# A change to a kernel

A Trainium2 kernel in Tile. Each change is traced through the code before it is run; then its result is given, and at the end why.

## The inputs

From the reference program:

~~~python
D_MODEL = 2048
BATCH = 1
SEQ = 256
DEPTH = 2
N_A = DEPTH // 2
N_B = DEPTH - N_A
N_HEADS = 16
HEAD_DIM = D_MODEL // N_HEADS
CONV_WIDTH = 3
D_FF = 4 * D_MODEL
BLOCK_Q = 128
NORM_EPS = 1e-6
kernel_name = "yoco_shortconv_stickbreaking_sandwich"
_drawn_inputs = setup_inputs
def setup_inputs(seed: int = 0) -> dict:
    key = jax.random.key(seed)
    ks = jax.random.split(key, 16)
    D = D_MODEL
    f32 = jnp.float32
    def nrm(k, shape, fan_in):
        return jax.random.normal(k, shape, f32) * (fan_in ** -0.5)
    def gain(k, shape):
        return 1.0 + 0.02 * jax.random.normal(k, shape, f32)
    return {
        "x": jax.random.normal(ks[0], (BATCH, SEQ, D), f32),
        "a_w_in": nrm(ks[1], (N_A, D, 3 * D), D),
        "a_conv_w": nrm(ks[2], (N_A, CONV_WIDTH, D), CONV_WIDTH),
        "a_w_out": nrm(ks[3], (N_A, D, D), D),
        "kv_norm_g": gain(ks[4], (D,)),
        "w_kv": nrm(ks[5], (D, 2 * D), D),
        "b_w_q": nrm(ks[6], (N_B, D, D), D),
        "b_w_o": nrm(ks[7], (N_B, D, D), D),
        "mix_pre_g": gain(ks[8], (DEPTH, D)),
        "mix_post_g": gain(ks[9], (DEPTH, D)),
        "mlp_pre_g": gain(ks[10], (DEPTH, D)),
        "mlp_post_g": gain(ks[11], (DEPTH, D)),
        "mlp_w_up": nrm(ks[12], (DEPTH, D, D_FF), D),
        "mlp_w_down": nrm(ks[13], (DEPTH, D_FF, D), D_FF),
    }
def setup_inputs(seed=0):
    import zlib
    import numpy as np
    out = dict(_drawn_inputs(seed))
    spreads = {}
    factors = {'kv_norm_g': 17.354, 'mix_post_g': 2.961, 'mlp_pre_g': 3.238, 'mlp_post_g': 3.686}
    for name, (base, spread) in spreads.items():
        noise = np.random.default_rng([zlib.crc32(name.encode()), seed]).standard_normal(out[name].shape)
        drawn = base * np.exp(spread * noise) if base else spread * noise
        out[name] = __import__('jax').numpy.asarray(drawn.astype(out[name].dtype))
    for name, factor in factors.items():
        out[name] = (out[name] * factor).astype(out[name].dtype)
    return out
~~~

## The kernel

This version passes the check below. Parts that the changes do not touch are left out, as marked.

~~~python
from heapq import heappop, heappush
import numpy as np
import concourse.bass as bass
import concourse.tile as tile
from concourse import mybir
from concourse._compat import with_exitstack
F32 = mybir.dt.float32
F32R = mybir.dt.float32r
AF = mybir.ActivationFunctionType
ALU = mybir.AluOpType
P = 128
D = 2048
T = 256
NB = T // P
KD = D // P
FF = 4 * D
NH = 16
EPS = 1e-6
LEAD = 6
CH = 8
CW = CH * P
HALF = CW // 2
EDGE = 4
OUT_EDGE = 6
LEAD_UP = 6
ALONE = 8
RING = 7
RAW = 5
AHEAD = 4
CALM = 12
UNIT = 1.36
TURNS = ((4.0, 5.5, 13.8, 19.5), (3.4, 6.0, 14.8, 21.0))
ROUNDS = (7.2, 15.4)
KV_FIRST = 1.3
KV_TURNS = ((6.0, 14.0, 19.0), (4.6, 7.4, 15.5, 20.5))
KV_LATE = (10.1, 12.5, 23.0)
SQUARES = 0.5
TILE_HIGH = 0.227
TILE_LOW = 0.12
FIRST = 2
WARM = 8
LATER = 7
STEPS = 8
NF = FF // STEPS // P
UP_BANK = 2
DOWN_BANKS = {(0, 0): 3, (0, 1): 4, (1, 0): 5, (1, 1): UP_BANK, 1: 6, 5: 7, 6: 0, 7: 1}
LAST_BANKS = [[6, 7], [0, 1]]
SEVEN = [((0, 1, 2, 3),) * 2] * (STEPS - 1) + [((0,), ())]
ORDER = ((0, 1, 2, 3), (1, 2, 3, 0))
IN_N = [j * KD + i for i in range(KD) for j in range(3)]
def lead_then_rows(ns, lead):
    return [(k, n) for k in range(KD) for n in ns[:lead]] + [(k, n) for n in ns[lead:] for k in range(KD)]
IN_LEAD = [(k, n) for k in range(KD) for n in IN_N[:LEAD]]
IN_TILES = IN_N[LEAD : 3 * KD // 2] + [2 * KD + i for i in range(KD // 2, KD)]
IN_UNITS = [("tile", i) for i in range(4)]
IN_UNITS += [unit for i in range(KD) for unit in (("pair", i), ("tile", 4 + i))]
IN_UNITS += [("tile", i) for i in range(4 + KD, len(IN_TILES))]
IN_AT = {unit: KD * LEAD // CH + 2 * i for i, unit in enumerate(IN_UNITS)}
IN_BANKS = [0, 1, 7] + [6] * (KD + 1) + [0, 1, 2, 0, 1, 3]
IN_PAIR_BANKS = {1: 0, (0, 0): 1, (0, 1): 2, 5: 3, 6: 4, 7: 5, (1, 0): 7}
TURN_BANKS = ((4, 5), (6, 7))
UP_FIRST = lead_then_rows(list(range(NF)), LEAD_UP)
UP_ORDER = lead_then_rows(list(range(NF)), 0)
def band_of(e, h):
    return 1 - (h + e) % 2
def step_chunks(e):
    return [
        (kind, c)
        for h in range(2) for i, m in enumerate(ORDER[h])
        for kind, c in [("up", 8 * h + 2 * i + t) for t in range(2)]
        + [("dn", band_of(e, h) * 8 + 2 * m + t) for t in range(2)]
    ]
G_KV, G_MIX1, G_C0, G_C1, G_C2 = range(5)
B_POST0, B_MLP0, B_MPOST0, B_POST1, B_MLP1, B_MPOST1 = range(6)
@with_exitstack
def trunk(ctx, tc, x, xT, vecs, rows, ws, out):
    nc = tc.nc
    ctx.enter_context(tc.manual_schedule(engines={mybir.EngineType.PE}))
    const = ctx.enter_context(tc.tile_pool(name="const", bufs=1))
    stat = ctx.enter_context(tc.tile_pool(name="stat", bufs=8))
    res = ctx.enter_context(tc.tile_pool(name="res", bufs=8))
    stream_x = ctx.enter_context(tc.tile_pool(name="h", bufs=NB))
    act = ctx.enter_context(tc.tile_pool(name="act", bufs=8))
    wpool = ctx.enter_context(tc.tile_pool(name="w", bufs=RAW))
    wsplit = ctx.enter_context(tc.tile_pool(name="ws", bufs=RING))
    psum = ctx.enter_context(tc.tile_pool(name="ps", bufs=1, space=bass.MemoryType.PSUM))
    gv = const.tile([P, 5, KD], F32, name="gv")
    def g(i, k):
        return gv[:, i, k : k + 1]
    ones = const.tile([P, P], F32, name="ones")
    nc.vector.memset(ones[:], 1.0)
    eps = const.tile([P, 1], F32, name="eps")
    nc.vector.memset(eps[:], EPS)
    def selected(pool, name, pattern, op, multiplier):
        t = pool.tile([P, P], F32, name=name)
        nc.gpsimd.affine_select(
            out=t[:], in_=ones[:], pattern=[[pattern, P]], compare_op=op,
            fill=0.0, base=0, channel_multiplier=multiplier,
        )
        return t
    ident = selected(const, "ident", 1, ALU.is_equal, -1)
    nc.scalar.preload_act_table_set("sqrt_and_others")
    def bank(i, name):
        return psum.tile([P, 512], F32, tag=f"b{i}", name=name)
    stream = []
    class Weights:
        def __init__(self, ap, gains=None):
            self.ap, self.gains = ap, gains
            self.base = len(stream)
            stream.extend((self, c) for c in range(ap.shape[0]))
    raw, parts, early = {}, {}, {}
# ... lines 112 to 115 left out
    def load_one():
        i = count["loaded"]
        if i >= len(stream):
            return
        w, c = stream[i]
        t = wpool.tile([P, CW], F32, tag="raw", name=f"raw{i}")
        n = HALF if i < FIRST else CW
        for a in range(0, CW, n):
            last_load[0] = nc.sync.dma_start(t[:, a : a + n], w.ap[c, :, a : a + n])
        raw[i] = t
        count["loaded"] += 1
    def pieces_of(i):
        w, c = stream[i]
        gains = w.gains(c) if w.gains else [None] * (4 if i < FIRST else 1)
        n = CW // len(gains)
        return [(slice(j * n, (j + 1) * n), gain) for j, gain in enumerate(gains)]
    def high_parts(i):
        while count["loaded"] <= i:
            load_one()
        hi = wsplit.tile([P, CW], F32R, tag="hi", name=f"whi{i}")
        lo = wsplit.tile([P, CW], F32R, tag="lo", name=f"wlo{i}")
        for j, (at, gain) in enumerate(pieces_of(i)):
            rounded = nc.scalar.activation(
                hi[:, at], raw[i][:, at], AF.Copy, scale=1.0 if gain is None else gain
            )
            if j < 2:
                early[i] = rounded
            if not count["apart"]:
                low_part(hi, lo, raw[i], at, gain)
        parts[i] = hi, lo
    def low_part(hi, lo, t, at, gain):
        if gain is None:
            nc.vector.tensor_tensor(lo[:, at], t[:, at], hi[:, at].bitcast(F32), op=ALU.subtract)
        else:
            nc.vector.scalar_tensor_tensor(
                lo[:, at], t[:, at], gain, hi[:, at].bitcast(F32), op0=ALU.mult, op1=ALU.subtract
            )
    def low_parts(until=None):
        while lows and (until is None or lows[0] <= until):
            i = lows.pop(0)
            for at, gain in pieces_of(i):
                low_part(*parts[i], raw[i], at, gain)
            raw.pop(i)
            load_one()
            if until is None:
                break
    def split_seven(i):
        while count["loaded"] <= i + 1:
            load_one()
        a, b = raw.pop(i), raw.pop(i + 1)
        sums = sevens[i].tile([P, 4, HALF], F32, tag="gpre", name="sums", bufs=1)
        t1, t2, t3, t4 = (sums[:, j, :] for j in range(4))
# ... lines 168 to 171 left out
        for name, src in (("a", b11), ("b", b[:]), ("t", sums[:, 0:2, :]), ("u", sums[:, 2:4, :])):
            n = 1 if name == "a" else 2
            src = src if n == 1 or name == "b" else src.rearrange("p a b -> p (a b)")
            hi = wsplit.tile([P, CW], F32R, tag="hi", name=f"whi{i}{name}")
            lo = wsplit.tile([P, CW], F32R, tag="lo", name=f"wlo{i}{name}")
            at = slice(0, n * HALF)
            nc.scalar.activation(hi[:, at], src, AF.Copy)
            low_part(hi, lo, src, at, None)
            factors += [(hi[:, j * HALF : (j + 1) * HALF], lo[:, j * HALF : (j + 1) * HALF]) for j in range(n)]
# ... lines 181 to 184 left out
    def split_one():
        i = count["split"]
        if i in sevens:
            split_seven(i)
            return
        high_parts(i)
        count["split"] += 1
        if count["apart"]:
            lows.append(i)
        else:
            raw.pop(i)
            load_one()
    def chunk(i, low=True):
        while count["split"] <= min(i + (AHEAD if i >= CALM else 2), len(stream) - 1, max(i, count["limit"])):
            split_one()
        if low:
            low_parts(i)
        return parts[i]
    def operand(name):
        return act.tile([P, 4, 2, NB, P], F32R, tag="x4", name=name)
    def part_of(xs, k, b, i):
        return xs[k // 4][:, k % 4, i, b, :]
    def split_tile(xs, k, src):
        hi, lo = xs[k // 4][:, k % 4, 0, :, :], xs[k // 4][:, k % 4, 1, :, :]
        src = src.rearrange("p (b t) -> p b t", b=NB)
        nc.scalar.activation(hi, src, AF.Copy)
        nc.vector.tensor_tensor(lo, src, hi.bitcast(F32), op=ALU.subtract)
    def transposed(src, to):
        for j in range(4):
            nc.tensor.transpose(to[:, j * P : (j + 1) * P], src[:, j * P : (j + 1) * P], ident[:])
        return to[:].rearrange("p (k t) -> p k t", k=4)
    def four_sums(to, a11, a21, a12, a22):
        s1, s2, s3, s4 = to
        for t, v, w, op in (
            (s1, a21, a22, ALU.add), (s2, s1, a11, ALU.subtract), (s3, a11, a21, ALU.subtract), (s4, a12, s2, ALU.subtract),
        ):
            nc.vector.tensor_tensor(t, v, w, op=op)
    def seven_products(x, sums, factors):
        b11, b21, b22, t1, t2, t3, t4 = factors
        s1, s2, s3, s4 = sums
        return (
            (1, x[0][0], b11), ((0, 0), x[1][0], b21), ((0, 1), s4, b22), (5, s1, t1), (6, s2, t2), (7, s3, t3),
            ((1, 0), x[1][1], t4),
        )
    def operand_from(src, x4, b, to):
        t = transposed(src, to)
        hi, lo = x4[:, :, 0, b, :], x4[:, :, 1, b, :]
        rounded = nc.scalar.activation(hi, t, AF.Copy)
        nc.vector.tensor_tensor(lo, t, hi.bitcast(F32), op=ALU.subtract)
        return rounded
    clock = {"us": 0.0, "seq": 0}
    due = []
    def at(delay, fn):
        heappush(due, (clock["us"] + delay, clock["seq"], fn))
        clock["seq"] += 1
    def spent(us):
        clock["us"] += us
        while due and due[0][0] <= clock["us"]:
            heappop(due)[2]()
    def allow(n):
        count["limit"] += n
        while count["split"] <= count["limit"]:
            split_one()
    class Group:
        def __init__(self, first, n, xs, banks, evict, ks=1):
            self.first, self.n, self.xs, self.banks, self.evict, self.ks = first, n, xs, banks, evict, ks
            self.ps = {}
            self.start = None
        def half(self, b, c, i):
            hi, lo = chunk(self.first + i)
            if (b, c) not in self.ps:
                self.ps[b, c] = bank(self.banks[b][c], f"acc{b}{c}")
            ps = self.ps[b, c]
            for k in range(self.ks):
                a = (k if self.ks == 2 else c) * HALF
                a = slice(a, a + HALF)
                xh, xl = (part_of(self.xs, i * self.ks + k, b, j) for j in range(2))
                nc.tensor.matmul(ps[:], xh, hi[:, a], start=i == 0 and k == 0, stop=False)
                nc.tensor.matmul(ps[:], xh, lo[:, a], start=False, stop=False)
                nc.tensor.matmul(ps[:], xl, hi[:, a], start=False, stop=i == self.n - 1 and k == self.ks - 1)
        def unit(self, b, i):
            for c in range(len(self.banks[b])):
                self.half(b, c, i)
            if i == self.n - 1:
                for c in range(len(self.banks[b])):
                    self.evict(b, c, self.ps.pop((b, c)))
            spent(UNIT)
        def both(self, i):
            for b in range(NB):
                self.unit(b, i)
        def last_units(self, b, edge):
            for c in range(2):
                for i in range(self.n - edge, self.n):
                    self.half(b, c, i)
                    if i == self.n - 1:
                        self.evict(b, c, self.ps.pop((b, c)))
                    spent(UNIT / 2)
# ... lines 282 to 297 left out
    def tbank():
        turned["i"] += 1
        return bank(turned["banks"][turned["i"] % 2], "tr")
    h = [None] * NB
    def piece(t, c):
        return t[:, c * 512 : (c + 1) * 512]
    def small(tag, cols=1, bufs=8):
        return stat.tile([P, cols], F32, tag=tag, name=tag, bufs=bufs)
    def inverse_root(total, bias, scale=1.0 / D):
        r = small("rstd")
        nc.scalar.activation(r[:], total, AF.Sqrt, bias=bias, scale=scale)
        nc.vector.reciprocal(r[:], r[:])
        return r
    class Norms:
        edge = EDGE
        def __init__(self, pool, gpost, gpre=None):
            self.pool, self.gpost, self.gpre = pool, gpost, gpre
            self.ss = [small("ss", 4) for _ in range(NB)]
            self.bias = [None] * NB
            self.mg = [[None] * 4 for _ in range(NB)]
            self.x4 = [None] * 4
            self.hs = [None] * NB
            self.r = [None] * NB
            self.u = {}
        def dump(self):
            return self.pool.tile([P, 512], F32, tag="sq", name="sq", bufs=1)
        def post(self, b, c, src, to, scale=None):
# ... lines 325 to 338 left out
        def add_up(self, b):
            t = self.bias[b] = small("bias")
            with tc.high_priority():
                nc.vector.tensor_tensor(t[:], self.ss[b][:, 0:1], self.ss[b][:, 1:2], op=ALU.add)
                nc.vector.tensor_tensor(t[:], t[:], self.ss[b][:, 2:3], op=ALU.add)
                nc.vector.tensor_scalar(t[:], t[:], 1.0 / D, EPS, op0=ALU.mult, op1=ALU.add)
        def gained(self, b, c, src, to, scale=None):
            with tc.high_priority():
                if scale is None:
                    nc.vector.tensor_tensor(to, src, piece(self.gpost, c), op=ALU.mult)
                else:
                    nc.vector.scalar_tensor_tensor(
                        to, src, scale, piece(self.gpost, c), op0=ALU.mult, op1=ALU.mult
                    )
            self.mg[b][c] = to
# ... lines 354 to 373 left out
        def second(self):
            allow(3)
            self.residual(1, 0)
            self.input(1, 0)
            self.residual(1, 1)
            at(TURNS[1][0] - 0.1, lambda: self.enter(1, 0))
            at(TURNS[1][0] - 0.05, lambda: self.input(1, 1))
            at(TURNS[1][0], low_parts)
            at(TURNS[1][0], lambda: allow(1))
            at(TURNS[1][1] - 0.1, lambda: self.enter(1, 1))
# ... lines 384 to 400 left out
        def over(self):
            low_parts(1 << 30)
            count["apart"] = False
            self.order.__exit__(None, None, None)
            for b in range(NB):
                at(SQUARES, lambda b=b: self.squares(b))
        def residual(self, b, c):
            with tc.high_priority():
                nc.vector.scalar_tensor_tensor(
                    piece(h[b], c), self.mg[b][c], self.r[b][:], piece(h[b], c), op0=ALU.mult, op1=ALU.add
                )
        def input(self, b, c):
            self.u[b, c] = piece(h[b], c)
            if self.gpre is not None:
                t = self.u[b, c] = self.pool.tile([P, 6 * P], F32, tag="hg", name="hg", bufs=5)[:, :512]
                with tc.high_priority():
                    nc.vector.tensor_tensor(t, piece(h[b], c), piece(self.gpre, c), op=ALU.mult)
        def enter(self, b, c):
            if self.x4[c] is None:
                self.x4[c] = operand("u4")
            with tc.high_priority():
                self.entered = operand_from(self.u.pop((b, c)), self.x4[c], b, tbank())
            if c == 2:
                self.square(b, 2)
                allow(1)
                low_parts()
        def square(self, b, c):
            nc.scalar.activation(
                self.dump()[:], piece(h[b], c), AF.Square, accum_out=self.hs[b][:, c : c + 1]
            )
        def begin(self):
            allow(0)
            count["apart"] = True
            self.order = tc.manual_schedule(engines={mybir.EngineType.DVE, mybir.EngineType.Activation})
            self.order.__enter__()
        def squares(self, b):
            s = self.hs[b]
            with tc.issue_after(self.entered.ins), tc.high_priority():
                if s is None:
                    s = self.hs[b] = small("hs", 4)
                    for c in range(3):
                        self.square(b, c)
                self.square(b, 3)
            nc.vector.tensor_tensor(s[:, 0:2], s[:, 0:2], s[:, 2:4], op=ALU.add)
            nc.vector.tensor_tensor(s[:, 0:1], s[:, 0:1], s[:, 1:2], op=ALU.add)
            self.hs[b] = inverse_root(s[:, 0:1], eps[:])
    class KeyNorms(Norms):
        def result_square(self, b, c, src, to, scale=None):
            with tc.high_priority():
                nc.scalar.activation(
                    self.dump()[:], src, AF.Square, scale=1.0 if scale is None else scale,
                    accum_out=self.ss[b][:, c : c + 1],
                )
        def root(self, b):
            with tc.high_priority():
                self.r[b] = inverse_root(self.ss[b][:, 3:4], self.bias[b][:])
            self.residual(b, 0)
            self.input(b, 0)
        def post(self, b, c, *what):
# ... lines 460 to 471 left out
            else:
                self.gained(*self.due.pop())
                self.add_up(1)
                self.root(1)
                low_parts()
                self.due.append(what)
                at(KV_TURNS[1][0], self.second)
                for i in range(1, 4):
# ... lines 480 to 483 left out
                for i in range(NB):
                    at(KV_LATE[2], lambda i=i: self.squares(i))
        def between(self, what):
            self.enter(0, 0)
            self.result_square(*what)
            self.residual(0, 1)
            self.input(0, 1)
            allow(1)
            self.due.append(what)
        def second(self):
            self.enter(1, 0)
            allow(1)
            for what in self.due:
                self.gained(*what)
            self.residual(1, 1)
            self.input(1, 1)
        def rest(self, c):
            for b in range(NB):
                self.residual(b, c)
                self.input(b, c)
        def turn(self, b, c):
            self.enter(b, c)
            if c == 1:
                low_parts()
                allow(1)
                if b:
                    self.rest(2)
        def enter(self, b, c):
            if self.x4[c] is None:
                self.x4[c] = operand("u4")
            with tc.high_priority():
                self.entered = operand_from(self.u.pop((b, c)), self.x4[c], b, tbank())
        def over(self):
            low_parts(1 << 30)
            count["apart"] = False
            count["limit"] = 1 << 30
            self.order.__exit__(None, None, None)
    class OutNorms(Norms):
        edge = OUT_EDGE
        def begin(self):
            self.order = tc.manual_schedule(engines={mybir.EngineType.DVE, mybir.EngineType.Activation})
            self.order.__enter__()
        def post(self, b, c, src, to, scale=None):
            t = self.pool.tile([P, 6 * P], F32, tag="hg", name="mgg", bufs=5)[:, :512] if c > 1 else to
            nc.scalar.activation(
                self.dump()[:], src, AF.Square, scale=1.0 if scale is None else scale,
                accum_out=self.ss[b][:, c : c + 1],
            )
            self.gained(b, c, src, t, scale)
# ... lines 533 to 536 left out
            elif c == 3:
                self.r[b] = inverse_root(self.ss[b][:, 3:4], self.bias[b][:])
                for i in range(3):
                    self.residual(b, i, [b * i % 2])
# ... lines 541 to 543 left out
        def residual(self, b, c, queues):
            n = 512 // len(queues)
            for i, q in enumerate(queues):
                a = slice(c * 512 + i * n, c * 512 + (i + 1) * n)
                nc.vector.scalar_tensor_tensor(
                    h[b][:, a], self.mg[b][c][:, i * n : (i + 1) * n], self.r[b][:], h[b][:, a],
                    op0=ALU.mult, op1=ALU.add,
                )
                (nc.scalar if q else nc.sync).dma_start(out[b * P : (b + 1) * P, a], h[b][:, a])
    def row(pool, i, tag):
        t = pool.tile([P, D], F32, tag=tag, name=tag, bufs=1)
        nc.gpsimd.dma_start(t[:], rows[i])
        return t
    def k_gains(i, tiles):
        return lambda c: [g(i, (c * tiles + j) % KD) for j in range(tiles)]
    W = {"in": Weights(ws["in"]), "out": Weights(ws["out"])}
    def mlp_weights(i):
        for step in range(STEPS + 1):
            W["mlp", i, step] = Weights(ws[f"mlp{i}{step}"])
    mlp_weights(0)
    W["v", 0] = Weights(ws["v0"], k_gains(G_KV, 1))
    for j in range(4):
        W["k", j] = Weights(ws[f"k{j}"], k_gains(G_KV, 2))
        W["q", j] = Weights(ws[f"q{j}"], k_gains(G_MIX1, 2))
    W["v", 1] = Weights(ws["v1"], k_gains(G_KV, 1))
    W["wo"] = Weights(ws["wo"])
    mlp_weights(1)
    def result():
        return res.tile([P, 512], F32, tag="mg", name="mg")[:]
    def convolution(tmp):
        rot = {"i": -1}
        def next_bank(name):
            rot["i"] += 1
            return bank(rot["i"] % 8, name)
        def tiny(tag, name=None, bufs=3, cols=T):
            return tmp.tile([P, cols], F32, tag=tag, name=name or tag, bufs=bufs)
        hpair = {}
        def load_x(q):
            if q < KD // 2:
                hpair[q] = res.tile([P, 2 * T], F32, tag="mg", name="x")[:]
                nc.sync.dma_start(hpair[q], xT[:, KD + q * 2 * T : KD + (q + 1) * 2 * T])
        gx = tmp.tile([P, KD + 2 * T], F32, tag="gx", name="gx", bufs=1)
        nc.sync.dma_start(gx[:], xT[:, : KD + 2 * T])
        hpair[0] = gx[:, KD:]
        for q in (1, 2):
            load_one()
            load_one()
            load_x(q)
        nc.sync.dma_start(gv[:], vecs.rearrange("p (g k) -> p g k", g=5))
        at_lead = {kn: i for i, kn in enumerate(IN_LEAD)}
        u = [operand("u4") for _ in range(4)]
        acc = tmp.tile([P, 2 * T], F32, tag="acc", name="acc", bufs=1)
        warm = bank(7, "warm")
        for _ in range(WARM):
            nc.tensor.matmul(warm[:, :P], ones[:], ones[:], start=True, stop=True)
        def mm(tiles, at, parts=(0, 1)):
            for part in parts:
                for ps, k, n in tiles:
                    i = at(k, n)
                    w = chunk(i // CH)[part][:, i % CH * P : (i % CH + 1) * P]
                    xs = u[k // 4][:, k % 4].rearrange("p a b t -> p (a b t)")
                    cols = T if part else 2 * T
                    nc.tensor.matmul(
                        ps[:, :cols], w, xs[:, :cols], start=k == 0 and part == parts[0],
                        stop=k == KD - 1 and part == parts[1], skip_group_check=parts[0] == 1,
                    )
        def combined(ps):
            b = tiny("half")
            nc.scalar.activation(b[:], ps[:, T:], AF.Copy)
            s = tiny("sum", bufs=LEAD + 2)
            nc.vector.tensor_tensor(s[:], ps[:, :T], b[:], op=ALU.add)
            return s
        def enter(k):
            x, gain = hpair[k // 2][:, k % 2 * T : (k % 2 + 1) * T].rearrange("p (b t) -> p b t", b=NB), gx[:, k : k + 1]
            hi, lo = u[k // 4][:, k % 4, 0, :, :], u[k // 4][:, k % 4, 1, :, :]
            entered[k] = nc.scalar.activation(hi, x, AF.Copy, scale=gain)
            nc.vector.scalar_tensor_tensor(lo, x, gain, hi.bitcast(F32), op0=ALU.mult, op1=ALU.subtract)
        entered = {}
        def squares(q, behind):
            sq = tmp.tile([P, 2 * T], F32, tag="sq", name="sq", bufs=1)
            with tc.issue_after(entered[behind].ins):
                nc.scalar.activation(sq[:], hpair[q], AF.Square)
            if q == 0:
                nc.vector.tensor_copy(acc[:], sq[:])
            else:
                nc.vector.tensor_tensor(acc[:], acc[:], sq[:], op=ALU.add)
        y = [None] * 4
        scale = {}
        mean = tmp.tile([P, P], F32, name="mean")
        nc.vector.memset(mean[:], 1.0 / D)
        def statistics():
            nc.vector.tensor_tensor(acc[:, :T], acc[:, :T], acc[:, T:], op=ALU.add)
            ps = bank(LEAD - 1, "ms")
            nc.tensor.matmul(ps[:, :T], mean[:], acc[:, :T], start=True, stop=True)
            r, r2 = tiny("rstd", bufs=1), tiny("rstd2", bufs=1)
            nc.scalar.activation(r[:], ps[:, :T], AF.Sqrt, bias=eps[:])
            nc.vector.reciprocal(r[:], r[:])
            nc.vector.tensor_tensor(r2[:], r[:], r[:], op=ALU.mult)
            scale["r"], scale["r2"] = r, r2
        def conv_tile(i, sx, sc, sb):
            nc.vector.tensor_tensor(sx[:], sx[:], sc[:], op=ALU.mult)
            convolved(i, [(sx[:], slice(0, T))], sb)
        def convolved(i, products, sb):
            v = tiny("v", bufs=2, cols=T + 2)
            nc.vector.memset(v[:, :2], 0.0)
            for src, at in products:
                nc.vector.tensor_tensor(v[:, 2 + at.start : 2 + at.stop], src, scale["r2"][:, at], op=ALU.mult)
            c = tiny("conv", bufs=2)
            nc.scalar.activation(c[:], v[:, 2:], AF.Copy, scale=g(G_C2, i))
            nc.vector.scalar_tensor_tensor(c[:], v[:, 1 : T + 1], g(G_C1, i), c[:], op0=ALU.mult, op1=ALU.add)
            nc.vector.scalar_tensor_tensor(c[:], v[:, :T], g(G_C0, i), c[:], op0=ALU.mult, op1=ALU.add)
            nc.vector.tensor_tensor(sb[:], sb[:], scale["r"][:], op=ALU.mult)
            nc.vector.tensor_tensor(sb[:], sb[:], c[:], op=ALU.mult)
            if y[i // 4] is None:
                y[i // 4] = operand("y4")
            split_tile(y, i, sb[:])
        pss = [next_bank("lead") for _ in range(LEAD)]
        for k in range(KD):
            if k % 2 == 0:
                load_x(k // 2 + 3)
            if k == 0:
                with tc.high_priority():
                    enter(0)
                chunk(0)
                with tc.issue_after(early[0].ins):
                    enter(1)
            elif k % 2 and k + 2 < KD:
                enter(k + 1)
                enter(k + 2)
            mm([(ps, k, n) for ps, n in zip(pss, IN_N[:LEAD])], lambda k, n: at_lead[k, n])
            if k % 2 and LATER <= k + 2 < KD:
                squares((k + 2 - LATER) // 2, k + 2)
        for q in range((KD + 1 - LATER) // 2, KD // 2):
            squares(q, KD - 1)
        lead = [combined(ps) for ps in pss]
        stores = [stream_x.tile([P, 4, 2, NB, P], F32R, tag="h", name="xsums") for _ in range(NB)]
        stores += [operand("xsums") for _ in range(2)]
        sums = []
        def sums_of_pair(q):
            a = tmp.tile([P, 2 * T], F32, tag="xa", name="xa", bufs=1)
            for j in range(2):
                nc.scalar.activation(
                    a[:, j * T : (j + 1) * T], hpair[q][:, j * T : (j + 1) * T], AF.Copy,
                    scale=gx[:, 2 * q + j : 2 * q + j + 1],
                )
            t = tmp.tile([P, 2, NB, P], F32, tag="xs", name="xs", bufs=1)
            four_sums([t[:, j // 2, j % 2, :] for j in range(4)], *(a[:, j * P : (j + 1) * P] for j in range(4)))
            hi, lo = (stores[q // 2][:, q % 2 * 2 : q % 2 * 2 + 2, j] for j in range(2))
            nc.scalar.activation(hi, t[:], AF.Copy)
            nc.vector.tensor_tensor(lo, t[:], hi.bitcast(F32), op=ALU.subtract)
            sums.append([[m[:, j // 2, j % 2, :] for m in (hi, lo)] for j in range(4)])
        group, results = {}, []
        def pair(i):
            q = i % (KD // 2)
            if q == 0:
                group.update((key, bank(n, "more" if key in (1, 5, 6, 7) else "acc")) for key, n in IN_PAIR_BANKS.items())
            x = [[[part_of(u, 2 * q + j, b, m) for m in range(2)] for b in range(NB)] for j in range(2)]
            for key, (xh, xl), (hi, lo) in seven_products(x, sums[q], chunk(IN_AT["pair", i])):
                nc.tensor.matmul(group[key][:], xh, hi, start=q == 0, stop=False)
                nc.tensor.matmul(group[key][:], xh, lo, start=False, stop=False)
                nc.tensor.matmul(group[key][:], xl, hi, start=False, stop=q == KD // 2 - 1)
            if q == KD // 2 - 1:
                r = {(b, c): result() for b in range(NB) for c in range(2)}
                with tc.high_priority():
                    nc.scalar.activation(r[0, 0], group[1][:], AF.Copy)
                    for to, a, ps in (
                        ((1, 1), (0, 0), 6), ((1, 0), (1, 1), 7), ((0, 1), (1, 1), 5), ((1, 1), (1, 0), 5),
                        ((0, 0), (0, 0), (0, 0)), ((0, 1), (0, 1), (0, 1)), ((1, 0), (1, 0), (1, 0)),
                    ):
                        nc.vector.tensor_tensor(r[to], r[a], group[ps][:], op=ALU.add)
                results.append(r)
        def gated():
            for c in range(2):
                for b in range(NB):
                    nc.vector.tensor_tensor(results[0][b, c], results[0][b, c], results[1][b, c], op=ALU.mult)
        def turn():
            for c in range(2):
                for b in range(NB):
                    to = bank(TURN_BANKS[c][b], "tr")
                    transposed(results[0][b, c], to)
                    for k in range(4):
                        late.setdefault(KD // 2 + 4 * c + k, []).append((to[:, k * P : (k + 1) * P], slice(b * P, (b + 1) * P)))
        for i in range(0, KD, 2):
            sevens[IN_AT["pair", i]] = sevens[IN_AT["pair", i + 1]] = tmp
        new, late, gates = [], {}, {}
        for kind, i in IN_UNITS:
            if kind == "pair":
                pair(i)
                continue
            if i < KD // 4:
                sums_of_pair(2 * i)
                sums_of_pair(2 * i + 1)
            at, n = IN_AT["tile", i], IN_TILES[i]
            ps = bank(IN_BANKS[i], "acc")
            behind = i < 4 or i >= KD + 4
            mm([(ps, k, n) for k in range(KD)], lambda k, n: at * CH + k, (1, 0) if behind and i % 2 == 0 else (0, 1))
            if not scale:
                statistics()
            s = combined(ps)
            if n >= 2 * KD + KD // 2:
                gates[n - 2 * KD] = s
            else:
                new.append(s)
                if lead and len(new) == 2:
                    conv_tile(LEAD // 3 - len(lead) // 3, *lead[:3])
                    del lead[:3]
                if len(new) == 3:
                    conv_tile(n - 2 * KD, *new)
                    new = []
            if i == KD + 3:
                gated()
            if i == KD + 5:
                turn()
                for b in range(NB):
                    h[b] = stream_x.tile([P, D], F32, tag="h", name="h")
                    nc.gpsimd.dma_start(h[b][:], x[b * P : (b + 1) * P, :])
            if late:
                for m in sorted(gates):
                    convolved(m, late[m], gates.pop(m))
        return y
    with tc.tile_pool(name="p_in", bufs=1, reuse_waits="tile") as tmp:
        y = convolution(tmp)
    def project(w, xs, n_groups, evict):
        groups = []
        for j in range(n_groups):
            banks = [[(4 * j + 2 * b + c) % 8 for c in range(2)] for b in range(NB)]
            groups.append(
                Group(w.base + j * KD, KD, xs, banks, lambda b, c, ps, j=j: evict(b, 2 * j + c, ps))
            )
        return groups
    def sublayer(norms):
        return lambda b, c, ps: norms.post(b, c, ps[:], result())
    def mlp(pool, i, before, after):
        u = before.x4
        part = [[None] * 4 for _ in range(NB)]
        held = {}
        scale = [None] * NB
        def two_parts(parts, src):
            hi, lo = parts
            nc.scalar.activation(hi, src, AF.Copy)
            nc.vector.tensor_tensor(lo, src, hi.bitcast(F32), op=ALU.subtract)
        class Hidden:
            def __init__(self, e):
                self.xs, self.sums = [None] * (NF // 4), {}
                first, second = SEVEN[e]
                self.pairs = [2 * m for m in first]
                self.apart = [2 * m for m in first if m not in second]
            def x(self, n, b):
                return [part_of(self.xs, n, b, j) for j in range(2)]
            def tile(self, n, ps, half):
                if n % 2 == 0:
                    held[n] = pool.tile([P, 2, T], F32, tag="s", name="s", bufs=2)
                both = held[n - n % 2]
                s = both[:, n % 2, :]
                with tc.high_priority():
                    nc.vector.tensor_tensor(s, ps[:, :T], half[:], op=ALU.add)
                nc.scalar.activation(s, s, AF.Relu)
                nc.scalar.activation(s, s, AF.Square)
                if self.xs[n // 4] is None:
                    self.xs[n // 4] = operand("hid4")
                if n - n % 2 in self.apart or n - n % 2 not in self.pairs:
                    split_tile(self.xs, n, s)
                if n % 2:
                    del held[n - 1]
                    if n - 1 in self.pairs:
                        self.sums[n - 1] = self.sums_of(n - 1, both)
            def sums_of(self, n, both):
# ... lines 811 to 815 left out
                for to, v, w, op in (
                    (s3, a11, a21, ALU.subtract), (s1, a21, a22, ALU.add),
                    (s2, s1, a11, ALU.subtract), (s4, a12, s2, ALU.subtract),
                ):
                    nc.vector.tensor_tensor(to, v, w, op=op)
                if apart:
                    one = pool.tile([P, 2, P], F32R, tag="d", name="sums", bufs=1)
# ... lines 823 to 828 left out
                more = pool.tile([P, 6 * P], F32R, tag="hg", name="sums", bufs=5)
# ... lines 830 to 833 left out
        def weight(part, first, m):
            return chunk(first + m // CH, part == 1)[part][:, m % CH * P : (m % CH + 1) * P]
        def high(first, m, k, n, number, b=None):
            if n not in pss:
                pss[n] = bank(number, "up")
            ps, x = pss[n][:].rearrange("p (a b t) -> p a b t", a=2, b=NB), u[k // 4][:, k % 4]
            if b is None:
                nc.tensor.matmul(ps, weight(0, first, m), x, start=k == 0, stop=False)
            else:
                nc.tensor.matmul(ps[:, :, b, :], weight(0, first, m), x[:, :, b, :], start=k == 0 and b == 0, stop=False)
            spent(TILE_HIGH if b is None else TILE_LOW)
        def low(first, m, k, n):
            x = u[k // 4][:, k % 4, 0].rearrange("p b t -> p (b t)")
            nc.tensor.matmul(pss[n][:, :T], weight(1, first, m), x, start=False, stop=k == KD - 1)
            spent(TILE_LOW)
        def finish(to, n):
            ps, half = pss.pop(n), pool.tile([P, T], F32, tag="half", name="half", bufs=2)
            with tc.high_priority():
                copied = nc.scalar.activation(half[:], ps[:, T:], AF.Copy)
            to.tile(n, ps, half)
            add_behind(copied)
        def add_behind(done):
            if adds:
                a, more = adds.pop(0)
                add = nc.gpsimd.dma_start(a, more, accum_op=ALU.add)
                tc.add_manual_dep(
                    add.ins, done.ins.name,
                    mybir.DependencyInfo(mybir.DependencyClass.Sync, mybir.DependencyReason.DATA), reason="spread",
                )
        def lead_up(to):
            first = W["mlp", i, 0].base
            place = {kn: m for m, kn in enumerate(UP_FIRST)}
            lead = list(range(LEAD_UP))
            alone = [(k, n) for k in range(ALONE) for n in lead]
            for b in range(NB):
                for k, n in sorted(alone, key=lambda kn: (kn[0] // 4, kn[1] // 3 if kn[0] < 4 else 0)):
# ... lines 870 to 872 left out
            for k in range(ALONE, KD):
                for n in lead:
                    high(first, place[k, n], k, n, n + 2)
                for n in lead:
                    low(first, place[k, n], k, n)
                    if k == KD - 1:
# ... lines 879 to 881 left out
        def whole_up(to, n, first, number):
            for k in range(KD):
                high(first, k, k, n, number)
            for k in range(KD):
                low(first, k, k, n)
            finish(to, n)
        def add(j, b, c, ps, last=False):
            r = part[b][2 * j + c]
            with tc.high_priority():
                if r is None:
                    r = part[b][2 * j + c] = result()
                    nc.scalar.activation(r, ps[:], AF.Copy)
                else:
                    nc.vector.tensor_tensor(r, r, ps[:], op=ALU.add)
            if last:
                after.post(b, 2 * j + c, r, r, scale[b][:])
        def add_later(j, p1, p5, p6, p7):
            t = pool.tile([P, 4, 512], F32, tag="gpost", name="more", bufs=1)
# ... lines 900 to 905 left out
            else:
                adds.append((r[1, 1], t5))
            for to, ps in evicted:
                nc.scalar.activation(to, ps[:], AF.Copy)
            adds.extend((
                (t6, t1), (r[0, 0], t1), (r[0, 1], t5), (r[1, 0], t7),
                (r[1, 1], t7), (r[0, 1], t6), (r[1, 0], t6), (r[1, 1], t6),
            ))
        def add_now(j, p1, p5, p6, p7):
            w = pool.tile([P, 4, 512], F32, tag="gpre", name="more", bufs=1)
            t, u2, u3, u4 = (w[:, m, :] for m in range(4))
            nc.scalar.activation(t, p1[:], AF.Copy)
            nc.vector.tensor_tensor(u2, t, p6[:], op=ALU.add)
            nc.vector.tensor_tensor(u3, u2, p7[:], op=ALU.add)
            nc.vector.tensor_tensor(u4, u2, p5[:], op=ALU.add)
            nc.vector.tensor_tensor(u2, u3, p5[:], op=ALU.add)
            rs = [part[b][2 * j + c] for b in range(NB) for c in range(2)]
            for r, v in zip(rs, (t, u4, u3, u2)):
                nc.vector.tensor_tensor(r, r, v, op=ALU.add)
        class Down:
            def __init__(self, j, plan):
                self.j, self.plan, self.ps = j, plan, {}
                sevens_at = [at for at in plan if at[1] in SEVEN[at[0]][at[2]]]
                whole_at = [at for at in plan if at not in sevens_at and at[0] == STEPS - 1]
                fifth_at = [at for at in plan if at not in whole_at]
                self.range = {
                    own: (ats[0], ats[-1])
                    for own, ats in (("sum", plan), ("more", sevens_at), ("fifth", fifth_at), ("whole", whole_at)) if ats
                }
            def products(self, key, own, at, factors):
                begin, end = self.range[own]
                if key not in self.ps:
                    self.ps[key] = bank(DOWN_BANKS[key], "acc" if own == "sum" else "more")
                for n, ((xh, xl), (hi, lo)) in enumerate(factors):
                    first, last = at == begin and n == 0, at == end and n == len(factors) - 1
                    nc.tensor.matmul(self.ps[key][:], xh, hi, start=first, stop=False)
                    nc.tensor.matmul(self.ps[key][:], xh, lo, start=False, stop=False)
                    self.done = nc.tensor.matmul(self.ps[key][:], xl, hi, start=False, stop=last)
            def pair(self, at, first, xs):
                e, m, _ = at
                seven = m in SEVEN[e][at[2]]
                (self.seven if seven else self.eight)(at, first, xs, 2 * m)
                if at == self.range["fifth"][1]:
                    ps = [self.ps.pop(n) for n in (1, 5, 6, 7)]
                    self.combine = lambda: (add_now if at[0] == STEPS - 1 else add_later)(self.j, *ps)
                    if at != self.plan[-1]:
# ... lines 952 to 959 left out
            def seven(self, at, first, xs, n):
                x = [[xs.x(n + j, b) for b in range(NB)] for j in range(2)]
                for key, a, w in seven_products(x, xs.sums[n], chunk(first)):
                    own = {1: "more", 5: "fifth", 6: "more", 7: "more"}.get(key, "sum")
                    self.products(key, own, at, [(a, w)])
                spent(3.5 * UNIT)
            def eight(self, at, first, xs, n):
                ws = [chunk(first + t) for t in range(2)]
                def products(key, own, x, c):
                    self.products(key, own, at, [
                        (x(t), [w[:, c * HALF : (c + 1) * HALF] for w in ws[t]]) for t in range(2)
                    ])
                products((0, 0), "sum", lambda t: xs.x(n + t, 0), 0)
                products((1, 0), "sum", lambda t: xs.x(n + t, 1), 0)
                products((0, 1), "sum", lambda t: xs.x(n + t, 0), 1)
                products((1, 1), "whole", lambda t: xs.x(n + t, 1), 1)
                spent(4 * UNIT)
# ... lines 977 to 1011 left out
    def sublayer_pool(name, post, pre):
        pool = tc.alloc_tile_pool(name=name, bufs=1, reuse_waits="tile")
        return pool, Norms(pool, row(pool, post, "gpost"), row(pool, pre, "gpre"))
# ... lines 1015 to 1023 left out
    held = {}
    rot = {"z": 0, "other": 0}
    def abank(name):
        kind = "z" if name == "z" else "other"
        rot[kind] += 1
        return bank((4 if kind == "z" else 6) + rot[kind] % 2, name)
    def temp(shape, tag, bufs, dt=F32):
        return held["pool"].tile(shape, dt, tag=tag, name=tag, bufs=bufs)
    def diagonal(x):
        return x.rearrange("p (a b) -> p a b", b=P)[:, 0:3:2, :]
    def table(name):
        tc.keep_in_program_order(nc.scalar.preload_act_table_set(name))
# ... lines 1036 to 1081 left out
    def mixed(hds):
        for hd in hds:
            a = logs.pop(hd)[1]
            ot = abank("o")
            hs = slice(hd % 4 * P, (hd % 4 + 1) * P)
            nc.tensor.matmul(ot[:, :T], v[0][hd // 4][:, hs], a[:, :T], start=True, stop=False)
            nc.tensor.matmul(ot[:, P:T], v[1][hd // 4][:, hs], a[:, T:], start=False, stop=True)
            if o[hd // 4] is None:
                o[hd // 4] = operand("o4")
            split_tile(o, hd, ot[:, :T])
    def pair(p):
        return (2 * p, 2 * p + 1)
    def keep_v(b, c, ps):
        v[b][c] = result()
        with tc.high_priority():
            if c % 2 == 0:
                nc.scalar.activation(v[b][c], ps[:], AF.Copy, scale=kv.hs[b][:])
            else:
                nc.vector.tensor_scalar(v[b][c], ps[:], kv.hs[b][:], None, op0=ALU.mult)
    def heads_of(j, to, scale, banks, then=None):
        def evict(b, c, ps):
            t = temp([P, 512], "tk", 1)
            nc.scalar.activation(t[:], ps[:], AF.Copy, scale=scale(b))
            if b == 0:
                to[j] = temp([P, 4, T], "kT" if to is kT else "qT", 2 if to is kT else 1)
            def turn():
                to_bank = abank("tr") if then and j == 3 else bank(banks[b][0], "tr")
                nc.vector.tensor_copy(to[j][:, :, b * P : (b + 1) * P], transposed(t, to_bank))
            at(3.0, turn)
            if b == 1 and then:
                then()
# ... lines 1113 to 1115 left out
        def mix(p):
            if p < NH // 4:
                mixed(pair(p))
        def each(delay, fn, p):
            for i, hd in enumerate(pair(p)):
                at(delay + 1.9 * i, lambda hd=hd: fn((hd,)))
# ... lines 1122 to 1139 left out
    def to_attention():
        pool0.release()
        pool = held["pool"] = tc.alloc_tile_pool(name="p_att", bufs=1, reuse_waits="tile")
        causal = selected(pool, "causal", 1, ALU.is_gt, -1)
        held["causal"] = causal[:].unsqueeze(1).to_broadcast([P, 2, P])
        for name, t in (("later", selected(pool, "later", -1, ALU.is_gt, 1)), ("ones", ones)):
            r = held[name] = pool.tile([P, P], F32R, name=f"{name}_r")
            nc.vector.tensor_copy(r[:], t[:])
        for b in range(NB):
            r = held["rq", b] = small("rq")
            nc.vector.tensor_scalar(r[:], kv.hs[b][:], float(P) ** -0.5, None, op0=ALU.mult)
    def into_mlp1():
        turned["banks"] = [0, 1]
        held["pool"].release()
        held["pool1"], held["mix1"] = sublayer_pool("p_mlp1", B_POST1, B_MLP1)
    def values(j):
        banks = [[0, 1], [2, 3]] if j else [[4, 5], [6, 7]]
        return Group(W["v", j].base, KD, kv.x4, banks, lambda b, c, ps: keep_v(b, 2 * j + c, ps))
    class Late:
        edge = EDGE
        def begin(self):
            held["mix1"].begin()
    groups = [values(0)]
    for j in range(4):
        for i, (name, to, scale) in enumerate((
            ("k", kT, lambda b: kv.hs[b][:]), ("q", qT, lambda b: held["rq", b][:]),
        )):
# ... lines 1167 to 1177 left out
def columns(v):
    return v.reshape(KD, P).T
def tiled(w, order):
    k, n = w.shape
    t = w.reshape(k // P, P, n // P, P).transpose(0, 2, 1, 3)
    ks, ns = zip(*order)
    t = t[list(ks), list(ns)]
    return np.ascontiguousarray(
        t.reshape(len(order) // CH, CH, P, P).transpose(0, 2, 1, 3).reshape(len(order) // CH, P, CW)
    )
def banded(w, cols=CW):
    k, n = w.shape
    m = CW // cols
    t = w.reshape(k // (P * m), m, P, n // cols, cols).transpose(3, 0, 2, 1, 4)
    return np.ascontiguousarray(t.reshape(-1, P, CW))
def kernel(**inputs):
# ... lines 1194 to 1236 left out
    ap = {
        k: nc.dram_tensor(k, v.shape, _mybir.dt.from_np(v.dtype), kind="ExternalInput").ap()
        for k, v in arrays.items()
    }
    out = nc.dram_tensor("out", (T, D), _mybir.dt.float32, kind="ExternalOutput").ap()
# ... lines 1242 to 1246 left out
~~~

## The check

Each version is built for the chip and then run in the instruction-level simulator with its race detector on. The run must end, and the outputs must be finite and agree with the reference within bounds. A version can fail by a data race, a semaphore race, a deadlock, NaN or inf, wrong values, a read of memory that it has not written, or a refusal by the build. The simulator fills memory that was never written with NaN and refuses most reads of bytes that still belong to an earlier tile. Tile gives a tile its slot at its first write; tiles of one tag take their slots in the order in which the code first writes them, while other ready work may be reordered; a deadlock over slots is found when the kernel is built. The race detector takes semaphore waits and drains, with what follows from them, as order. Queue order serves between TensorE's matmuls and transposes, except in the row-tile case below; on another engine it does not order a compute instruction's write after an earlier compute instruction's read, whatever the distance. It also counts as data races, when nothing orders them, two engines on one PSUM bank and 32-partition quadrant, reads included; two matmuls from different row tiles of one tiling mode into one bank and quadrant; and two Pool instructions in which different Q7 cores both read or both write the same 16 partitions, the cores being counted from each operand's start partition. A wait on an engine's compute instruction covers its earlier compute instructions. Most reads of SBUF or PSUM bytes last written under another tensor's name are refused, padding included.

## Change 1, to the kernel above

~~~diff
--- before.py
+++ after.py
@@ -39,7 +39,6 @@
 TILE_LOW = 0.12
 FIRST = 2
 WARM = 8
-LATER = 7
 STEPS = 8
 NF = FF // STEPS // P
 UP_BANK = 2
@@ -592,7 +591,6 @@
         nc.sync.dma_start(gv[:], vecs.rearrange("p (g k) -> p g k", g=5))
         at_lead = {kn: i for i, kn in enumerate(IN_LEAD)}
         u = [operand("u4") for _ in range(4)]
-        acc = tmp.tile([P, 2 * T], F32, tag="acc", name="acc", bufs=1)
         warm = bank(7, "warm")
         for _ in range(WARM):
             nc.tensor.matmul(warm[:, :P], ones[:], ones[:], start=True, stop=True)
@@ -607,10 +605,12 @@
                         ps[:, :cols], w, xs[:, :cols], start=k == 0 and part == parts[0],
                         stop=k == KD - 1 and part == parts[1], skip_group_check=parts[0] == 1,
                     )
-        def combined(ps):
+        def combined(ps, then=None):
             b = tiny("half")
-            nc.scalar.activation(b[:], ps[:, T:], AF.Copy)
-            s = tiny("sum", bufs=LEAD + 2)
+            copied = nc.scalar.activation(b[:], ps[:, T:], AF.Copy)
+            if then:
+                then(copied)
+            s = tiny("sum", bufs=LEAD + 5)
             nc.vector.tensor_tensor(s[:], ps[:, :T], b[:], op=ALU.add)
             return s
         def enter(k):
@@ -619,26 +619,33 @@
             entered[k] = nc.scalar.activation(hi, x, AF.Copy, scale=gain)
             nc.vector.scalar_tensor_tensor(lo, x, gain, hi.bitcast(F32), op0=ALU.mult, op1=ALU.subtract)
         entered = {}
-        def squares(q, behind):
-            sq = tmp.tile([P, 2 * T], F32, tag="sq", name="sq", bufs=1)
-            with tc.issue_after(entered[behind].ins):
-                nc.scalar.activation(sq[:], hpair[q], AF.Square)
-            if q == 0:
-                nc.vector.tensor_copy(acc[:], sq[:])
-            else:
-                nc.vector.tensor_tensor(acc[:], acc[:], sq[:], op=ALU.add)
         y = [None] * 4
         scale = {}
-        mean = tmp.tile([P, P], F32, name="mean")
-        nc.vector.memset(mean[:], 1.0 / D)
+        xrows = []
+        def load_rows(behind):
+            for b in range(NB):
+                t = act.tile([P, D], F32, tag="x4", name="xrows")
+                load = nc.gpsimd.dma_start(t[:], x[b * P : (b + 1) * P, :])
+                tc.add_manual_dep(
+                    load.ins, behind.ins.name,
+                    mybir.DependencyInfo(mybir.DependencyClass.Sync, mybir.DependencyReason.DATA), reason="later",
+                )
+                xrows.append(t)
         def statistics():
-            nc.vector.tensor_tensor(acc[:, :T], acc[:, :T], acc[:, T:], op=ALU.add)
             ps = bank(LEAD - 1, "ms")
-            nc.tensor.matmul(ps[:, :T], mean[:], acc[:, :T], start=True, stop=True)
+            for b, t in enumerate(xrows):
+                ss = small("ss", 4)
+                for c in range(2):
+                    a = slice(c * D // 2, (c + 1) * D // 2)
+                    nc.scalar.activation(t[:, a], t[:, a], AF.Square, accum_out=ss[:, c : c + 1])
+                nc.vector.tensor_tensor(ss[:, 0:1], ss[:, 0:1], ss[:, 1:2], op=ALU.add)
+                r = inverse_root(ss[:, 0:1], eps[:])
+                only = tmp.tile([P, P], F32, tag="only", name="only", bufs=2)
+                nc.vector.tensor_scalar(only[:], ident[:], r[:], None, op0=ALU.mult)
+                nc.tensor.matmul(ps[:, b * P : (b + 1) * P], ones[:], only[:], start=True, stop=True)
             r, r2 = tiny("rstd", bufs=1), tiny("rstd2", bufs=1)
-            nc.scalar.activation(r[:], ps[:, :T], AF.Sqrt, bias=eps[:])
-            nc.vector.reciprocal(r[:], r[:])
-            nc.vector.tensor_tensor(r2[:], r[:], r[:], op=ALU.mult)
+            nc.scalar.activation(r[:], ps[:, :T], AF.Copy)
+            nc.scalar.activation(r2[:], ps[:, :T], AF.Square)
             scale["r"], scale["r2"] = r, r2
         def conv_tile(i, sx, sc, sb):
             nc.vector.tensor_tensor(sx[:], sx[:], sc[:], op=ALU.mult)
@@ -671,11 +678,8 @@
                 enter(k + 1)
                 enter(k + 2)
             mm([(ps, k, n) for ps, n in zip(pss, IN_N[:LEAD])], lambda k, n: at_lead[k, n])
-            if k % 2 and LATER <= k + 2 < KD:
-                squares((k + 2 - LATER) // 2, k + 2)
-        for q in range((KD + 1 - LATER) // 2, KD // 2):
-            squares(q, KD - 1)
         lead = [combined(ps) for ps in pss]
+        waiting = [(i, *lead[3 * i : 3 * i + 3]) for i in range(LEAD // 3)]
         stores = [stream_x.tile([P, 4, 2, NB, P], F32R, tag="h", name="xsums") for _ in range(NB)]
         stores += [operand("xsums") for _ in range(2)]
         sums = []
@@ -737,19 +741,18 @@
             ps = bank(IN_BANKS[i], "acc")
             behind = i < 4 or i >= KD + 4
             mm([(ps, k, n) for k in range(KD)], lambda k, n: at * CH + k, (1, 0) if behind and i % 2 == 0 else (0, 1))
-            if not scale:
+            s = combined(ps, load_rows if i == 0 else None)
+            if i == 4:
                 statistics()
-            s = combined(ps)
             if n >= 2 * KD + KD // 2:
                 gates[n - 2 * KD] = s
             else:
                 new.append(s)
-                if lead and len(new) == 2:
-                    conv_tile(LEAD // 3 - len(lead) // 3, *lead[:3])
-                    del lead[:3]
                 if len(new) == 3:
-                    conv_tile(n - 2 * KD, *new)
+                    waiting.append((n - 2 * KD, *new))
                     new = []
+                if scale and waiting:
+                    conv_tile(*waiting.pop(0))
             if i == KD + 3:
                 gated()
             if i == KD + 5:
~~~

### Trace

1. The diff, in order.
 - `LATER` goes.
 - Tile `acc` ([P, 512] fp32) goes.
 - `combined` gains `then`; tag "sum" goes from 8 slots to 11.
 - `squares`, tag "sq" in `tmp`, and `mean` go.
 - `load_rows` adds two [P, 2048] fp32 tiles under tag "x4" of `act`, filled by Pool-queue DMAs with a Sync dependency on a ScalarE copy.
 - `statistics` is rewritten: Square with accumulator, a diagonal `only` (2 slots), one fp32 matmul per row block into `bank(LEAD - 1, "ms")`, then Copy and Square to `r` and `r2`.
 - The two loops calling `squares` go.
 - `waiting` replaces the deletion from `lead`.
 - `statistics()` moves from the first tile (i = 0, before `combined`) to i = 4, after `combined`.

2. `LATER`, `acc`, `sq`, `mean`: is a reader left? `squares` and the old `statistics` were the only printed users. `entered[behind]` is still set in `enter` and needs no reader. The `dump` tag "sq" belongs to another pool object, passed as `self.pool`. This closes. The removed ordering, `issue_after(entered[behind].ins)`, served only the removed Square.

3. Space: per partition, `acc` frees 2048 B, `sq` 2048 B, `mean` 512 B; "sum" adds 3 × 1024 B, `only` adds 2 × 512 B. The net is -512 B. An x4 operand is 4·2·2·128·4 = 8192 B and a row tile 2048·4 = 8192 B, so that tag keeps its size. Space is not a concern.

4. "sum" slots: six leads plus tiles 0, 1, 2, 3 and 4 make 11 live sums when `statistics` is traced at i = 4. `LEAD + 5` is 11, so tile 4's sum has a slot without any release. At i = 4 `waiting` holds triples 0 and 1 from the leads and triple 2 (completed at i = 2); `conv_tile(*waiting.pop(0))` then frees sums for i = 5. Up to i = 17 there are 14 pops for 2 + 6 = 8 triples. The list empties, and the indices match the third member `n - 2 * KD`.

5. "x4" slots, 8 in all. First writes in code order are: u0 to u3; then the two `xrows` at i = 0; then `stores[2]` at i = 2 and `stores[3]` at i = 3. That is 8. The ninth is `y[0]`, written in the first `convolved` at i = 4. Can it get a slot? The row tiles are last accessed by the Squares in `statistics`, so both come free for y[0] and y[1], provided `statistics` does not itself wait on them. The Squares need only the DMAs, whose dependency is tile 0's copy. This place closes.

6. Arithmetic of the new `statistics`: `inverse_root(ss[:, 0:1], eps[:])` gives 1/sqrt(sum/D + eps) per token on partitions. `only` is the identity scaled per partition, and ones.T @ only repeats r[t] over all 128 partitions, columns b·128 to b·128+127. Each matmul has `start=True`; the second clears bits but not data, and nothing accumulates, as the Trainium skill's PSUM page states. `r2` is the square of that. The values would be right. Operands are legal: ScalarE writes SBUF in place, the DVE diagonal has one tensor input and a scalar, and fp32 PSUM is read by ScalarE.

7. Now the bank of the moved matmul. `bank(LEAD - 1, "ms")` is bank 5, tag "b5", in a pool with `bufs=1`. Who holds b5 at i = 4? First the sixth lead accumulator: `next_bank` gives 0 to 5. Its reads end in `lead = [combined(ps) for ps in pss]`, so at i = 0, the old place, b5 was free.

8. Unit order: `IN_UNITS = [("tile", i) for i in range(4)]`, then `(("pair", i), ("tile", 4 + i))`. So the sequence is tile 0, 1, 2, 3, pair 0, tile 4, pair 1, tile 5, and so on through pair 7, tile 11 to pair 15, tile 19, then tiles 20 to 25. Pair 0 precedes tile 4. At pair 0, q = 0, `group.update(...)` takes every entry of `IN_PAIR_BANKS`: 1→0, (0,0)→1, (0,1)→2, 5→3, 6→4, 7→5, (1,0)→7. Key 7 is b5. `seven_products` yields `(7, s3, t3)`, so pair 0 writes it with `start=q == 0` and the tile holds the slot.

9. When is key 7's tile released? Its matmuls continue through q = 7, and its reader is in `if q == KD // 2 - 1`, the step `((1, 0), (1, 1), 7)`. That is pair 7, six tiles after tile 4. A release depends on all accessors, so b5 comes free only after pair 7's matmuls and that DVE add.

10. Is there an escape? The "ms" tile is traced at tile 4, and its first write is `nc.tensor.matmul(ps[:, b * P : (b + 1) * P], ones[:], only[:], ...)`. The whole of `trunk` runs under `tc.manual_schedule(engines={mybir.EngineType.PE})`, so TensorE instructions keep the code's order. Pairs 1 to 7 come behind this matmul on that queue. The matmul waits for b5; b5 waits for pair 7; pair 7 waits behind the matmul. Nothing else could supply a slot: `bufs=1`, and banks 0 to 5 and 7 are in the group with bank 6 serving the tiles (`IN_BANKS` entries 3 to 19 are 6).

11. Could the index i = 4 mean something earlier than pair 0? The test `if i == 4:` stands after the `if kind == "pair": ... continue`, so i is a tile index, and tile 4 is the sixth unit, one after pair 0. The cycle stands for every reordering of the other engines.

12. Remaining places. `load_rows` uses the outer `x`, since `enter` and `pair` bind their own local `x`. The DMA writes the whole row tile before the Squares read it. `ss` columns 0 and 1 are written by the two accumulators before being added. `gated` and `turn` are unchanged. None of these is reached as a run.

13. Weighing: the cycle over tag "b5" between the "ms" matmul at tile 4 and the pair group's key 7 is certain on every schedule, and is found when slots are assigned at build. No earlier fault was found. The forecast is a deadlock.

Verdict before the run: it deadlocks (chance of passing: 3 in 100).

### Result

The version deadlocked.

~~~text
DeadlockException: Deadlock detected!
Tile v_1134 (needed by I-1135, InstMemset from kernel.py::655) is waiting for a slot of tag 'v' (without tag= or offset=, a tile's tag is its name) of pool 'p_in' (bufs=2); all of that tag's slots are held by v_1027, v_919.
Tile h_2581 (needed by I-2582, InstDMACopy from kernel.py::762) is waiting for a slot of tag 'h' (without tag= or offset=, a tile's tag is its name) of pool 'h' (bufs=2); all of that tag's slots are held by xsums_482, xsums_483.
Tile whi28b_940 (needed by I-942, InstActivation from kernel.py::177) is waiting for a slot of tag 'hi' of pool 'ws' (bufs=7); all of that tag's slots are held by whi24a_803, whi24b_807, whi24t_811, whi24u_815, whi26_845, whi27_859, whi28a_936.
Tile ms_893 (needed by I-903, InstMatmult from kernel.py::645) is waiting for a slot of tag 'b5' of pool 'ps' (bufs=1); all of that tag's slots are held by more_796.
Tile sums_1038 (needed by I-1039, InstTensorTensor from kernel.py::169) is waiting for a slot of tag 'gpre' of pool 'p_in' (bufs=1); all of that tag's slots are held by sums_931.
Tile raw34_982 (needed by I-983, InstDMACopy from kernel.py::123) is waiting for a slot of tag 'raw' of pool 'w' (bufs=5); all of that tag's slots are held by raw29_821, raw30_849, raw31_863, raw32_952, raw33_954.
If the tiles on a line above must be live at the same time, raise bufs= for their tag or give some of them another tag.
  line 1245, in kernel: with _tile.TileContext(nc) as tc:
~~~

## Trying a fix

Steps 7 to 10 found this fault. ms_893, for I-903 at line 645, waits for tag 'b5', held by more_796: the pair group's key 7. The lines for 'v', 'h', 'hi', 'gpre' and 'raw' are work blocked behind it. Bank 6 lies outside that group.

~~~diff
--- before.py
+++ after.py
@@ -633,5 +633,5 @@
                 xrows.append(t)
         def statistics():
-            ps = bank(LEAD - 1, "ms")
+            ps = bank(IN_BANKS[4], "ms")
             for b, t in enumerate(xrows):
                 ss = small("ss", 4)
~~~

IN_BANKS[4] is 6, which no entry of IN_PAIR_BANKS uses. Tile 4's accumulator is read by combined before statistics is traced, so "ms" needs only those two reads; tile 5 then waits for the Copy and Square. No wait points at later TensorE work. The 11 sums and 8 "x4" slots still suffice. What remains is a hidden fault in the row loads or their accumulation, which seems unlikely. Chance of passing: 88 in 100.

The patched version passed the check.

The run confirms that nothing else stops this version in the check; it was not run on a chip. The patch cures the fault and keeps the whole change. It adds a wait: tile 5 also waits for the two ScalarE reads of "ms". The forecast's ""ms" needs only those two reads" holds for the slot alone; the matmul also waits for `only[:]`, hence the row loads. No other printed place shows the slip.

## Why change 1 failed

The rule comes from the code: under `tc.manual_schedule` for TensorE, a matmul that takes a single-slot bank may not stand between the first and last matmuls of an accumulation group holding that bank. Before the change, `statistics()` ran at the first tile, after the leads were combined and before pair 0 opened its group, so bank 5 was idle.

On a chip. The build stops while the instructions are being ordered, so no program exists and nothing reaches a chip.

The trace in hindsight. The forecast was right, and for the right cause. Steps 7 to 10 decided it, and they hold.

Step 4 is false in "there are 14 pops for 2 + 6 = 8 triples": i = 4 to 17 gives 14 chances, and `if scale and waiting` allows 8 pops. Its conclusion, an empty list, holds. Step 2 is false in "`squares` and the old `statistics` were the only printed users": `LATER` was read in the `if` and in the `for` that called `squares`. The diff removes both, so its conclusion, that no reader is left, holds. Step 1 calls these "two loops"; the first is an `if` inside the loop over `k`, which stays.

The patched version keeps the new row loads, the `only` diagonal and the "sum" slots, so the conclusions of steps 3 to 6 held in that run.

To carry over. When a call that takes a single-slot PSUM bank moves later in an order-kept TensorE stream, list which accumulation groups are open at the new place and check that its bank is in none of them.
